# A change to a kernel

A Trainium2 kernel in raw Bass. Each change is traced through the code before it is run; then its result is given, and at the end why.

## The inputs

From the reference program:

~~~python
D_MODEL = 1024
BATCH = 1
SEQ = 256
DEPTH = 1
MEM_LEN = 256
ROPE_THETA = 500000.0
EPS = 1e-6
NEG = -1e30
Q_BLOCK = 128
N_BRANCH = 3
BRANCH_WIDTH = 512
A_HEADS = 8
A_HEAD_DIM = 64
A_ROT = A_HEAD_DIM // 4
IDX_HEADS = 8
IDX_DIM = 64
IDX_ROT = IDX_DIM // 4
TOPK_MAX = 256
B_HEADS = 8
B_NOPE = 64
B_ROPE = 32
B_VDIM = 64
B_QK = B_NOPE + B_ROPE
B_Q_RANK = 384
B_KV_RANK = 256
M_HEADS = 4
M_HEAD_DIM = 128
SPLITS = (
    A_HEADS * A_HEAD_DIM,
    A_HEADS * A_HEAD_DIM,
    A_HEADS * A_HEAD_DIM,
    IDX_HEADS * IDX_DIM,
    IDX_DIM,
    IDX_HEADS,
    BRANCH_WIDTH,
    B_Q_RANK,
    B_KV_RANK,
    B_ROPE,
    BRANCH_WIDTH,
    M_HEADS * M_HEAD_DIM,
    BRANCH_WIDTH,
    N_BRANCH * D_MODEL,
)
D_IN = (4 * A_HEADS * A_HEAD_DIM + IDX_DIM + IDX_HEADS + BRANCH_WIDTH
        + B_Q_RANK + B_KV_RANK + B_ROPE + BRANCH_WIDTH
        + M_HEADS * M_HEAD_DIM + BRANCH_WIDTH + N_BRANCH * D_MODEL)
CHUNK = 64
DA_HEADS = 4
DA_QK_DIM = D_MODEL // 16
def setup_inputs(seed=0):
    out = dict(first_inputs(seed))
    for name, value in second_inputs(seed + 1).items():
        if name != "x":
            out[name + "_2"] = value
    return out
def setup_inputs(seed=0):
    import zlib
    import numpy as np
    out = dict(_drawn_inputs(seed))
    spreads = {}
    factors = {'g_qn_a': 4.446,
     'g_kn_a': 7.616,
     'g_cq': 5.809,
     'g_ckv': 5.054,
     'g_qn_b': 5.232,
     'g_kn_b': 5.168,
     'g_mem': 8.0,
     'g_qn_m': 6.777,
     'g_kn_m': 7.871,
     'da_out_norm_2': 2.77,
     'norm_cross_2': 8.0,
     'norm_mem_2': 4.029,
     'cross_q_norm_2': 8.0,
     'cross_k_norm_2': 5.317,
     'b_group_2': 28.64,
     'b_expert_2': 29.377,
     'gla_out_norm_2': 4.15,
     'norm_ffn_2': 8.0}
    for name, (base, spread) in spreads.items():
        noise = np.random.default_rng([zlib.crc32(name.encode()), seed]).standard_normal(out[name].shape)
        drawn = base * np.exp(spread * noise) if base else spread * noise
        out[name] = __import__('jax').numpy.asarray(drawn.astype(out[name].dtype))
    for name, factor in factors.items():
        out[name] = (out[name] * factor).astype(out[name].dtype)
    return out
~~~

## The kernel

This version passes the check below. Parts that the changes do not touch are left out, as marked.

~~~python
import math
from contextlib import ExitStack
import numpy as np
import concourse.bass as bass
from concourse import mybir
F32 = mybir.dt.float32
I32 = mybir.dt.int32
BF16 = mybir.dt.bfloat16
U32 = mybir.dt.uint32
ALU = mybir.AluOpType
ACT = mybir.ActivationFunctionType
AX_X = mybir.AxisListType.X
P = 128
D = 1024
S = 256
TT = S // P
KD = D // P
# ... lines 18 to 23 left out
N_EXPERTS = 32
N_GROUPS = 4
PER_GROUP = N_EXPERTS // N_GROUPS
D_EXPERT = 512
GROUP = 4
CAP = 128 // GROUP
GROUPS = N_EXPERTS // GROUP
# ... lines 31 to 33 left out
RING = 4
STREAM = 10
IN_QA, IN_KI, IN_ZA, IN_CQ, IN_CKV, IN_ZB, IN_QM, IN_ZM, IN_GATES = 0, 2048, 2120, 2632, 3016, 3304, 3816, 4328, 4840
PJ_QA, PJ_KA, PJ_VA, PJ_QI, PJ_KI, PJ_WI, PJ_CKV, PJ_KR, PJ_CQ, PJ_QM, PJ_W = 0, 512, 1024, 1536, 2048, 2112, 2120, 2376, 2408, 2792, 3304
GC_NORM, GC_MEM, GC_MIX, GC_CROSS, GC_MEM2, GC_CQ, GC_CKV, GC_GATEB, GC_N = 0, 8, 16, 24, 32, 40, 43, 45, 47
GB_A, GB_B, GB_M, GB_DA, GB_DAO, GB_GLAO, GB_X, GB_ROUTE, GB_LAM, GB_N = 0, 128, 320, 576, 704, 832, 960, 1472, 1508, 1764
def two_block_layer(nc, A, out):
    ctx = ExitStack()
    with ctx:
        def sb(name, cols, dt=F32, parts=P):
            return ctx.enter_context(nc.sbuf_tensor(name, [parts, cols], dt))
        def sem(name):
            return ctx.enter_context(nc.semaphore(name))
        ring = sb("ring", RING * SLOT)
        PJ = sb("PJ", 2 * SLOT)
        BIG1 = sb("BIG1", 3072 + 1024 + TT * D)
        ZT = BIG1[:, 0:3072]
        PT = BIG1[:, 3072:4096]
        X = BIG1[:, 4096:6144]
        BIG2 = sb("BIG2", TT * D + 768 + TT * S + KD * S)
        R3 = BIG2[:, 0:2048]
        IX = BIG2[:, 2048:2816]
        SEL = BIG2[:, 2816:3328]
        XT = BIG2[:, 3328:5376]
        R1 = sb("R1", TT * D)
        R2 = sb("R2", KD * S)
        R4 = sb("R4", 1536)
        R5 = sb("R5", 4096)
        SQE = sb("SQE", SLOT)
        ident = sb("ident", P)
        causal = sb("causal", S)
        past = sb("past", P)
# ... lines 66 to 72 stand in the diff
        GC = sb("GC", GC_N)
        GF = sb("GF", KD)
        GB = sb("GB", GB_N)
        pos_i = sb("pos_i", TT, I32)
        trig = PJ[:, 7936:8128]
        iota_i = trig[:, 0:64].bitcast(I32)
        GW = PJ[0:16, 7680:7936]
        GRT = R4[0:16, 0:S]
        WR = R4[:, 0:KD * 36]
        RT = R4[:, 512:1056]
        SQ = SQE[:, 0:2048]
        SME = SQE[:, 2048:4096]
        SM, EX = SME[:, 0:1024], SME[:, 1024:2048]
        GR = EX[0:GC_N, 512:640]
        ROT = PT[:, 0:512]
        MS = sb("MS", 32)
        NW = sb("NW", 4 * 32)
        NWI = sb("NWI", 32, I32)
        RS = sb("RS", 32)
        SMALL = sb("SMALL", 80)
        FLAG = sb("FLAG", 1, I32)
        slots = [ring[:, i * SLOT:(i + 1) * SLOT] for i in range(RING)] + [PJ[:, 0:SLOT], PJ[:, SLOT:2 * SLOT]]
        def v2(t, n=D):
            return t[:, 0:TT * n].rearrange("p (t n) -> p t n", t=TT)
        def kt(ap, k):
            return ap.rearrange("p (k s) -> p k s", k=k)
        X3, R1v, R3v = v2(X), v2(R1), v2(R3)
        ZTv = v2(ZT)
        XT3, R2T = kt(XT[:, :], KD), kt(R2[:, :], KD)
        PJ3 = PJ[:, 0:TT * PJ_W].rearrange("p (t n) -> p t n", t=TT)
        QB = R4[:, :].rearrange("p (t n) -> p t n", t=TT)
        KB = R2[:, 0:1536].rearrange("p (t h d) -> p t h d", t=TT, h=8)
        KNB = R3[:, 0:1024].rearrange("p (t h d) -> p t h d", t=TT, h=8)
        VB = R3[:, 1024:2048].rearrange("p (t h d) -> p t h d", t=TT, h=8)
        CQT, CKVT = kt(R2[:, 0:768], 3), kt(R2[:, 768:1280], 2)
        YT = kt(ZT[:, :], 12)
        QPAD = kt(R5[:, 0:2048], 8)
        KT4 = kt(R5[:, 2048:3072], 4)
        KIT = R5[:, 2048:2304]
        QBT, KBT = kt(R5[:, 0:2048], 8), kt(R5[:, 2048:4096], 8)
        QMT, KMT = kt(R5[:, 0:1024], 4), kt(R5[:, 1024:2048], 4)
# ... lines 114 to 116 left out
        KNZ, KPZ, QLZ = (kt(ZT[:, i * 1024:(i + 1) * 1024], 4) for i in range(3))
        QP, QN, KE = (kt(PJ[:, 5120 + i * 512:5632 + i * 512], 2) for i in range(3))
# ... lines 119 to 121 left out
        LZ, LA, LG_, LSUM = (T[:, i * 512:(i + 1) * 512] for T in (SM, EX) for i in range(2))
# ... lines 123 to 126 left out
        CQ8, CK8 = kt(R5[:, 0:2048], 8), kt(R5[:, 2048:4096], 8)
# ... lines 128 to 146 left out
        M_xt = kt(R1[:, 0:1024], KD)
        M_o, M_gated, M_hid = R2[:, 0:1024], R2[:, 1024:1536], R2[:, 1536:2048]
        M_hidt, M_place = kt(R3[:, 0:512], 4), R3[:, 512:768]
        M_pick, M_gpick = (R3[:, 768 + i * 256:1024 + i * 256].rearrange("p (t n) -> p t n", t=TT) for i in range(2))
        spare = [R5[:, :], SQE[:, :], BIG2[:, 1280:5376], BIG1[:, 2048:6144]]
        OUT = v2(R1)
        ACC = [ctx.enter_context(nc.psum_tensor(f"ACC{i}", [P, 1024], F32)) for i in range(2)]
        AUX = [ctx.enter_context(nc.psum_tensor(f"AUX{i}", [P, 512], F32)) for i in range(4)]
# ... lines 155 to 180 left out
        masked = sem("masked")
        exped = sem("exped")
        normed = sem("normed")
        tanh_ready = sem("tanh_ready")
        merged_ready = sem("merged_ready")
        lambda_dots = sem("lambda_dots")
        lambda_exp = sem("lambda_exp")
        decay_a = sem("decay_a")
        decay_e = sem("decay_e")
        gla_products = sem("gla_products")
        gla_padded = sem("gla_padded")
        mix_ready = sem("mix_ready")
        route_work = sem("route_work")
        route_exp = sem("route_exp")
        route_ready = sem("route_ready")
        rank_ready = sem("rank_ready")
        flag_ready = sem("flag_ready")
        dve_steps = sem("dve_steps")
        act_steps = sem("act_steps")
        pool_steps = sem("pool_steps")
        x_in_sum = sem("x_in_sum")
        moe_landed = [sem(f"moe_landed{i}") for i in range(STREAM)]
        moe_picks = sem("moe_picks")
        moe_gathered = sem("moe_gathered")
        moe_input = sem("moe_input")
        moe_gate = sem("moe_gate")
        moe_up = sem("moe_up")
        moe_tanh = sem("moe_tanh")
        moe_hidden = sem("moe_hidden")
        moe_turned = sem("moe_turned")
# ... lines 211 to 217 stand in the diff
        all_input = sem("all_input")
        all_gate = sem("all_gate")
        all_tanh = sem("all_tanh")
        all_gated = sem("all_gated")
        all_hidden = sem("all_hidden")
# ... lines 223 to 231 stand in the diff
        def cols(w, a, b, k=KD):
            return w.rearrange("(k p) n -> p k n", p=P)[:, 0:k, a:b]
        W1, W2 = A["w_in"][0], A["w_in_2"][0]
        chunks = [
            ("mk", 512, [(0, cols(A["w_mem_kv"][0], 0, 512))]),
            ("mv", 512, [(0, cols(A["w_mem_kv"][0], 512, 1024))]),
            ("cq", 384, [(0, cols(W1, IN_CQ, IN_CQ + 384))]),
            ("small", 360, [(0, cols(W1, IN_KI, IN_KI + 72)), (72, cols(W1, IN_CKV, IN_CKV + 288))]),
            ("qi", 512, [(0, cols(W1, 1536, 2048))]),
            ("uq", 768, [(0, cols(A["w_uq"][0], 0, 768, 3))]),
            ("ukv", 1024, [(0, cols(A["w_ukv"][0], 0, 1024, 2))]),
            ("qa", 512, [(0, cols(W1, 0, 512))]),
            ("ka", 512, [(0, cols(W1, 512, 1024))]),
            ("va", 512, [(0, cols(W1, 1024, 1536))]),
            ("za", 512, [(0, cols(W1, IN_ZA, IN_ZA + 512))]),
            ("zb", 512, [(0, cols(W1, IN_ZB, IN_ZB + 512))]),
            ("qm", 512, [(0, cols(W1, IN_QM, IN_QM + 512))]),
            ("zm", 512, [(0, cols(W1, IN_ZM, IN_ZM + 512))]),
        ]
        for n in range(3):
            for h in range(2):
                chunks.append((f"gate{n}{h}", 512, [(0, cols(W1, IN_GATES + n * D + h * 512, IN_GATES + n * D + h * 512 + 512))]))
            chunks.append((f"wb{n}", 1024, [(0, cols(A["w_branch"][0, n], 0, 1024, 4))]))
        for h in range(2):
# ... lines 256 to 287 left out
        def wait_full(eng, key):
            if key in acc_no:
                n = acc_no[key]
                eng.wait_ge(acc_full[n % 2], n // 2 + 1)
                return ACC[n % 2]
            b, n = aux_no[key]
            eng.wait_ge(aux_full[b], n + 1)
            return AUX[b]
# ... lines 296 to 360 left out
        WG, WU, WD = (A[n][0] for n in ("w_e_gate_2", "w_e_up_2", "w_e_down_2"))
        stream = [slots[4], slots[5]] + [slots[chunk_at[name] % RING] for name in ("wcq0", "wcq1")] + spare[0:2] + [
            slots[chunk_at[name] % RING] for name in ("wco0", "wco1")] + spare[2:4]
        def load_no(g, kind, e):
            return (g * 3 + kind) * GROUP + e
        all_gates, all_down = [kt(stream[i], KD) for i in range(2)], kt(stream[2], 4)
        block = ctx.enter_context(nc.Block())
        @block.tensor
        def _(pe):
            def acc(key):
# ... lines 371 to 374 left out
                return ACC[n % 2], acc_full[n % 2]
            def aux(b, key):
# ... lines 377 to 381 left out
                return AUX[b], aux_full[b]
# ... lines 383 to 441 left out
            def attend(name, a=0, b=None):
                score, value, dims = branches[name]
                U = len(units[name])
                for s in range(a, U + 3 if b is None else b):
# ... lines 446 to 466 left out
                    if s >= 3:
# ... lines 468 to 473 left out
                        for d in range(dims):
                            for j in range(nk // P):
                                first, last = j == 0, j == nk // P - 1
                                if name == "DA":
                                    mm = nc.tensor.matmul(bank[:, 0:P], p[:, j * P:(j + 1) * P], value(j, h, d),
                                                          start=first, stop=last)
                                elif name in ("A", "B"):
                                    for i in range(2):
                                        mm = nc.tensor.matmul(bank[64 * i:64 * i + 64, i * P:(i + 1) * P],
                                                              value(j, h, d)[:, 64 * i:64 * i + 64],
                                                              p[:, j * 256 + i * P:j * 256 + (i + 1) * P],
                                                              start=first, stop=last)
                                else:
                                    mm = nc.tensor.matmul(bank[:, d * 256:(d + 1) * 256], value(j, h, d),
                                                          p[:, j * 256:(j + 1) * 256], start=first, stop=last)
# ... lines 489 to 662 left out
            for t in range(TT):
                bank, full = aux(3, ("gla", t))
                for h in range(4):
                    o = bank[:, h * P:(h + 1) * P]
                    nc.tensor.matmul(o, ATT[:, t, h, :], GV[:, t, h * P:(h + 1) * P], start=True, stop=False,
                                     skip_group_check=True)
                    for c in range(2):
                        if 2 * t + c:
                            mm = nc.tensor.matmul(bank[64 * c:64 * c + 64, h * P:(h + 1) * P],
                                                  QLZ[:, h, t * P + 64 * c:t * P + 64 * c + 64],
                                                  ST[:, 2 * t + c - 1, h // 2, :], start=False, stop=(c == 1),
                                                  skip_group_check=True)
# ... lines 675 to 717 left out
            for t in range(TT):
                bank, full = acc(("wco", t))
                for head in range(4):
# ... lines 721 to 726 left out
                    for h in range(2):
                        wait_chunk(f"wco{h}")
                        for i in (2 * head, 2 * head + 1):
                            mm = nc.tensor.matmul(bank[:, h * 512:(h + 1) * 512], XT3[:, i, t * P:(t + 1) * P],
                                                  slot_of(f"wco{h}")[:, i, :], start=(i == 0), stop=(i == KD - 1),
                                                  skip_group_check=True)
# ... lines 733 to 738 left out
            def start_sum(t):
                wait_drained(pe, ("wco", t))
                for h in range(2):
                    mm = nc.tensor.matmul(ACC[t][:, h * 512:(h + 1) * 512], ident[:, :], X3[:, t, h * 512:(h + 1) * 512],
                                          start=True, stop=False, skip_group_check=True)
                return mm
            for t in range(TT):
                if t:
                    start_sum(0)
                    turn_rows("x3", 4, [1], spread=0)
                wait_turned("x3", [t])
                for i in range(KD):
                    mm = nc.tensor.matmul(bank[:, 36 * t:36 * t + 36], XT3[:, i, t * P:(t + 1) * P], WR3[:, i, :],
                                          start=(i == 0), stop=(i == KD - 1))
            mm.then_inc(full, 1)
            start_sum(1).then_inc(x_in_sum, 1)
            pe.wait_ge(route_ready, 1)
            bank, full = aux(1, "ranks")
            nc.tensor.matmul(bank[:, 0:32], before[:, :], R_sel[:, 0, :], start=True, stop=True)
            nc.tensor.matmul(bank[:, 32:64], before[:, :], R_sel[:, 1, :], start=True, stop=False)
            nc.tensor.matmul(bank[:, 32:64], ones[:, :], R_sel[:, 0, :], start=False, stop=True)
            nc.tensor.matmul(bank[:, 64:96], ones[:, :], R_sel[:, 0, :], start=True, stop=False)
            nc.tensor.matmul(bank[:, 64:96], ones[:, :], R_sel[:, 1, :], start=False, stop=True).then_inc(full, 1)
            def gather():
                for k in range(KD):
                    for t in range(TT):
# ... lines 765 to 773 stand in the diff
                for k in range(KD):
                    for e in range(GROUP):
                        r = slice(CAP * e, CAP * e + CAP)
                        mm = nc.tensor.matmul(bank[r, :], M_xt[:, k, r], w[e][:, k, :], start=(k == 0), stop=(k == KD - 1))
                mm.then_inc(done, 1)
            pe.wait_ge(moe_picks, 1)
            wait_drained(pe, "router")
            wait_drained(pe, "ranks")
            gather()
            for g in range(GROUPS):
                pe.wait_ge(moe_input, g + 1)
                expert_rows(AUX[2], g, 0, moe_gate)
                expert_rows(AUX[3], g, 1, moe_up)
                if g + 1 < GROUPS:
                    pe.wait_ge(moe_picks, g + 2)
                    gather()
                pe.wait_ge(moe_hidden, g + 1)
                for j in range(4):
                    mm = nc.tensor.transpose(AUX[2][:, j * P:(j + 1) * P], M_hid[:, j * P:(j + 1) * P], ident[:, :])
                mm.then_inc(moe_turned, 1)
                for t in range(TT):
                    mm = nc.tensor.transpose(AUX[3][:, t * P:(t + 1) * P], M_gpick[:, t, :], ident[:, :])
# ... lines 796 to 814 stand in the diff
                pe.wait_ge(moe_input, GROUPS)
                for h in range(2):
                    pe.wait_ge(moe_out[h], GROUPS)
                for t in range(TT):
                    for g in range(2):
                        for j, src in enumerate(jobs["x3", t, g]):
                            mm = nc.tensor.transpose(AUX[2 * t + g][:, j * P:(j + 1) * P], src, ident[:, :])
                mm.then_inc(all_rows_turned, 1)
                pe.wait_ge(all_input, 1)
                with pe.Fori(0, N_EXPERTS) as e:
                    for s in range(3):
                        pe.wait_ge(all_landed[s], e * 16 + 16)
                    for t in range(TT):
                        for k in range(KD):
                            nc.tensor.matmul(AUX[0][:, :], XT3[:, k, t * P:(t + 1) * P], all_gates[0][:, k, :],
                                             start=(k == 0), stop=(k == KD - 1))
                        for k in range(KD):
                            mm = nc.tensor.matmul(AUX[1][:, :], XT3[:, k, t * P:(t + 1) * P], all_gates[1][:, k, :],
                                                  start=(k == 0), stop=(k == KD - 1))
                        mm.then_inc(all_gate, 1)
                        pe.wait_ge(all_hidden, e * 2 + t + 1)
                        for j in range(4):
                            mm = nc.tensor.transpose(AUX[2][:, j * P:(j + 1) * P], M_hid[:, j * P:(j + 1) * P], ident[:, :])
                        mm.then_inc(all_turned, 1)
                        pe.wait_ge(all_hidden_t, e * 2 + t + 1)
# ... lines 840 to 853 stand in the diff
            for dst, src in gains:
                sp.dma_start(dst, src).then_inc(gains_landed, 16)
            for c, (name, width, parts) in enumerate(chunks):
                if c >= RING:
                    wait_full(sp, last_job[chunks[c - RING][0]])
                for first, src in parts:
                    k, n = src.shape[1], src.shape[2]
                    dst = slot_of(name)[:, 0:k, first:first + n]
                    sp.dma_start(dst, src).then_inc(slot_landed[c % RING], 16)
                if c == 0:
                    sp.dma_start(X3, rows(A["x"])).then_inc(x_landed, 16)
                if c == RING - 1:
                    for dst, src in small:
                        sp.dma_start(dst, src, allow_slow_non_contiguous=dst.dtype == I32).then_inc(small_landed, 16)
                if name == "wout0":
                    wait_full(sp, ("merged", 1, 1))
                    wait_full(sp, ("merged", 1, 0))
                    sp.dma_start(R1v, rows(A["mem_2"])).then_inc(mem2_landed, 16)
            wait_full(sp, ("mix", 1, 1))
            wait_full(sp, ("mix", 1, 0))
            for name, a, b in (("w_group_2", 0, 4), ("w_expert_2", 4, 36)):
                sp.dma_start(kt(WR, KD)[:, :, a:b], A[name][0].rearrange("(p k) n -> p k n", k=KD)).then_inc(router_landed, 16)
            for g in range(GROUPS):
                for kind, w in enumerate((WG, WU, WD)):
                    for e in range(GROUP):
                        n = load_no(g, kind, e)
                        if n in (2, 3):
                            wait_full(sp, last_job[f"wcq{n - 2}"])
                        elif n == 4:
                            wait_full(sp, ("S", first_unit["C"] + 3))
                            wait_full(sp, ("T", first_unit["C"] + 3))
                        elif n in (6, 7):
                            wait_full(sp, last_job[f"wco{n - 6}"])
                        elif n == 8:
# ... lines 888 to 900 stand in the diff
                    srcs = [w[bass.ds(e, 1), :, :].rearrange("e (p k) n -> p (e k) n", p=P) for w in (WG, WU, WD)]
                    sp.wait_ge(all_gate, e * 2)
                    sp.dma_start(all_gates[0], srcs[0]).then_inc(all_landed[0], 16)
# ... lines 904 to 913 stand in the diff
            def link(ins):
                steps[0] += 1
                ins.then_inc(pool_steps, 1)
                pool.wait_ge(pool_steps, steps[0])
            g = nc.gpsimd
            g.memset(ident[:, :], 0.0)
            g.memset(causal[:, :], 0.0)
            g.memset(past[:, :], 1.0)
# ... lines 922 to 928 stand in the diff
            g.tensor_copy(iota[:, :], iota_i[:, :])
            g.affine_select(out=ident[:, :], in_=ident[:, :], compare_op=ALU.not_equal, fill=1.0, base=0,
                            pattern=[[-1, P]], channel_multiplier=1)
            g.affine_select(out=causal[:, 128:256], in_=causal[:, 128:256], compare_op=ALU.is_ge, fill=NEG, base=0,
                            pattern=[[-1, P]], channel_multiplier=1)
            g.affine_select(out=past[:, :], in_=past[:, :], compare_op=ALU.is_ge, fill=0.0, base=0,
                            pattern=[[1, P]], channel_multiplier=-1)
            g.affine_select(out=future[:, :], in_=future[:, :], compare_op=ALU.is_gt, fill=0.0, base=0,
                            pattern=[[-1, P]], channel_multiplier=1)
            link(g.affine_select(out=before[:, :], in_=before[:, :], compare_op=ALU.is_gt, fill=0.0, base=0,
                                 pattern=[[1, P]], channel_multiplier=-1))
            link(g.memset(past[0:64, 64:128], 0.0))
            link(g.memset(future[64:128, 0:64], 0.0))
            g.tensor_scalar(pref[:, 0:8], iota[:, 0:8], -1.0, 8.0, ALU.mult, ALU.add)
            g.tensor_scalar(pref[:, 8:12], iota[:, 0:4], -1.0, 4.0, ALU.mult, ALU.add).then_inc(consts_ready, 1)
            g.memset(QPAD, 0.0).then_inc(pads_cleared, 1)
            def rope(view, t, off, half, step, groups):
                x = view[:, :, off:off + 2 * half].rearrange("p g (a d) -> p g a d", a=2)
                tab = [trig[:, c + 16 * t:c + 16 * t + 16].rearrange("p (d s) -> p d s", s=step)[:, :, 0]
                       .unsqueeze(1).unsqueeze(1).broadcast_to([P, groups, 2, half]) for c in (160, 128)]
                n = groups * 2 * half
                xc, xs = (ROT[:, i * 256:i * 256 + n].rearrange("p (g a d) -> p g a d", g=groups, a=2) for i in range(2))
                g.tensor_tensor(xc, x, tab[0], ALU.mult)
                link(g.tensor_tensor(xs, x, tab[1], ALU.mult))
                g.tensor_tensor(x[:, :, 0, :], xc[:, :, 0, :], xs[:, :, 1, :], ALU.subtract)
# ... lines 954 to 961 left out
            for t in range(TT):
                for i in range(2):
                    last = g.tensor_copy(EX[:, t * P + 64 * i:t * P + 64 * i + 64], PJ3[:, t, PJ_KI:PJ_KI + 64])
            last.then_inc(roped, 1)
            wait_drained(pool, "ukv0")
            wait_drained(pool, "ukv1")
            for t in range(TT):
                g.tensor_copy(KB[:, t, :, 0:64], KNB[:, t, :, :])
                last = g.tensor_copy(KB[:, t, :, 64:96],
                                     PJ3[:, t, PJ_KR:PJ_KR + 32].unsqueeze(1).broadcast_to([P, 8, 32]))
            last.then_inc(kb_joined, 1)
# ... lines 973 to 985 left out
            link(g.memset(causal[:, 128:256], 0.0))
            g.memset(causal[0:64, 192:256], NEG).then_inc(pads_cleared, 1)
# ... lines 988 to 992 left out
            g.tensor_tensor(QP, kt(GQ, 2), kt(EP, 2), ALU.mult)
            g.tensor_tensor(QN, kt(GQ, 2), kt(EN, 2), ALU.mult)
            g.tensor_tensor(KE, kt(GK, 2), kt(EE, 2), ALU.mult).then_inc(gla_products, 1)
        @block.scalar
        def _(act):
            a_ = nc.scalar
# ... lines 999 to 1003 left out
            def square_rows(n, src, junk, ready, tiles=range(TT)):
                for r in ready:
                    wait_drained(act, r) if r in acc_no else act.wait_ge(*r)
                for t in tiles:
                    last = a_.activation(junk[:, t, :], src[:, t, :], ACT.Square, scale=D ** -0.5,
                                         accum_out=SMALL[:, 64 + t:65 + t])
                last.then_inc(rows_squared, 1)
            sq_calls = [0]
            def square_heads(src, dst, w):
# ... lines 1013 to 1015 left out
                a_.activation(dst, src, ACT.Square, scale=w ** -0.5).then_inc(squares_ready, 1)
            def drain(key, pairs):
                bank = wait_full(act, key)
                for dst, src in pairs:
                    last = a_.activation(dst, src(bank), ACT.Copy)
                last.then_inc(free_sem(key), 1)
# ... lines 1022 to 1032 left out
            def soften(name, a=0, b=None):
                U = len(units[name])
                for s in range(a, U + 2 if b is None else b):
                    if s < U:
# ... lines 1037 to 1040 left out
                        for i in range(2):
                            last = a_.activation(e[:, i, :], e[:, i, :], ACT.Exp, bias=stat(u, 0)[:, i:i + 1],
                                                 accum_out=stat(u, 1)[:, i:i + 1])
                        last.then_inc(exped, 1)
                    if s >= 2:
# ... lines 1046 to 1051 left out
                        a_.activation(buf(PT, u)[:, 0:n], bank[:, 0:n], ACT.Copy).then_inc(free_sem(("T", u)), 1)
# ... lines 1053 to 1057 left out
            a_.activation(trig[:, 128:192], trig[:, 64:128], ACT.Sin).then_inc(trig_ready, 1)
            def drain_mem(key, c):
                bank = wait_full(act, key)
                for t in range(TT):
                    last = a_.activation(R1v[:, t, c:c + 512], bank[:, t * 512:(t + 1) * 512], ACT.Copy,
                                         scale=SMALL[:, 74 + t:75 + t])
                last.then_inc(free_sem(key), 1)
# ... lines 1065 to 1073 left out
            for t in range(TT):
                for j, (c, w) in enumerate(((PJ_CQ, 384), (PJ_CKV, 256))):
                    junk = ((SM[:, 0:384], SM[:, 384:640]), (SM[:, 640:1024], EX[:, 768:1024]))[t][j]
                    last = a_.activation(junk, PJ3[:, t, c:c + w], ACT.Square, scale=w ** -0.5,
                                         accum_out=SMALL[:, 68 + 2 * t + j:69 + 2 * t + j])
            last.then_inc(rows_squared, 1)
# ... lines 1080 to 1095 left out
            for n in range(8):
# ... lines 1097 to 1100 left out
                a_.activation(buf(SM, n)[:, 0:2 * nk], bank[:, 0:2 * nk], ACT.Relu).then_inc(free_sem(("dots", n)), 1)
# ... lines 1102 to 1106 left out
            def tanh_of(key, dst, cols_=lambda b: b[:, :], done=None):
                bank = wait_full(act, key)
                a_.activation(dst, cols_(bank), ACT.Tanh, scale=0.5).then_inc(done or tanh_ready, 1)
# ... lines 1110 to 1147 left out
            a_.activation(GQ, bank[:, 0:512], ACT.Copy, scale=64 ** -0.5)
            a_.activation(GK, bank[:, 512:1024], ACT.Copy).then_inc(free_sem("gqk"), 1)
            bank = wait_full(act, "gate_z")
            for h in range(2):
                last = a_.activation(LZ[:, h * S:(h + 1) * S], bank[:, h * S:(h + 1) * S], ACT.Identity,
                                     bias=GC[:, GC_GATEB + h:GC_GATEB + h + 1])
            last.then_inc(free_sem("gate_z"), 1)
            wait_drained(act, "gate_z")
            link(a_.activation(LA, LZ, ACT.Abs))
            link(a_.activation(LA, LA, ACT.Exp, scale=-1.0))
            a_.activation(LA, LA, ACT.Ln, bias=1.0).then_inc(decay_a, 1)
# ... lines 1159 to 1163 left out
            a_.activation(EP, LC, ACT.Exp)
            a_.activation(EN, LC, ACT.Exp, scale=-1.0)
            a_.activation(EE, LE, ACT.Exp)
            a_.activation(EL, LSUM, ACT.Exp).then_inc(decay_e, 1)
# ... lines 1168 to 1175 left out
            a_.activation(SMALL[:, 50:52], SMALL[:, 48:50], ACT.Exp).then_inc(lambda_exp, 1)
# ... lines 1177 to 1193 left out
                    drain_turned(("mix", t, h), XT3[:, 4 * h:4 * h + 4, :], 4)
            drain("ckv3", by_token(R3v, 512))
            square_heads(R1[:, :], SQ[:, :], 256)
            for t in range(TT):
                square_rows(4, X3, ZTv, [("wo", t)], [t])
            CQN = v2(R2)
            for t in range(TT):
                for h in range(2):
                    key = ("wcq", t, h)
                    bank = wait_full(act, key)
                    square_heads(bank[:, 0:512], SQ[:, t * D + h * 512:t * D + h * 512 + 512], 256)
                    drain(key, [(CQN[:, t, h * 512:(h + 1) * 512], lambda b: b[:, 0:512])])
                if t:
                    for k in range(TT):
                        for h in range(2):
                            drain_turned(("xk", k, h), CK8[:, 4 * h:4 * h + 4, :], 4)
                for h in range(2):
                    drain_turned(("xq", t, h), CQ8[:, 4 * h:4 * h + 4, :], 4)
            soften("C")
            for t in range(TT):
                square_rows(5, X3, ZTv, [("wco", t)], [t])
            act.wait_ge(route_exp, 1)
            a_.activation(R_exp, R_dif, ACT.Exp).then_inc(route_exp, 1)
            for g in range(GROUPS):
                act.wait_ge(moe_gate, g + 1)
# ... lines 1219 to 1235 stand in the diff
            steps = [0]
            def link(ins):
                steps[0] += 1
                ins.then_inc(dve_steps, 1)
                dve.wait_ge(dve_steps, steps[0])
            def rsqrt(n, src):
                x, y, a, b = (NW[:, i * 32:i * 32 + n] for i in range(4))
                link(v.tensor_scalar(x, src, EPS, None, ALU.add))
                link(v.tensor_scalar(NWI[:, 0:n], x.bitcast(I32), 1, None, ALU.logical_shift_right))
                seed = v.tensor_scalar(y.bitcast(I32), NWI[:, 0:n], -1.0, RSQRT_SEED, ALU.mult, ALU.add)
                if n > 1:
                    link(seed)
                if n == 1:
                    link(v.tensor_scalar(a, x, -0.5, None, ALU.mult))
                for k in range(3):
                    if n == 1:
                        link(v.scalar_tensor_tensor(out=b, in0=y, scalar=y, in1=a, op0=ALU.mult, op1=ALU.mult))
                    else:
                        link(v.tensor_tensor(a, y, y, ALU.mult))
                        link(v.scalar_tensor_tensor(out=b, in0=a, scalar=-0.5, in1=x, op0=ALU.mult, op1=ALU.mult))
                    dst = RS[:, 0:n] if k == 2 else y
                    link(v.scalar_tensor_tensor(out=dst, in0=b, scalar=1.5, in1=y, op0=ALU.add, op1=ALU.mult))
            def norm_rows(n, src, dst, squared):
                dve.wait_ge(rows_squared, squared)
# ... lines 1260 to 1295 left out
            def mask_scores(name, u, t, h):
# ... lines 1297 to 1302 left out
                mask = {"A": None if t is None else SEL3[:, t or 0, 0:nk], "B": causal[:, S - nk:S],
                        "DA": causal[:, S - nk:S]}.get(name)
# ... lines 1305 to 1429 left out
            for t in range(TT):
                nk = keys_of(t)
                ins = v.tensor_tensor(IX3[:, t, 0:nk], IX3[:, t, 0:nk], causal[:, S - nk:S], ALU.add)
# ... lines 1433 to 1445 left out
            for t in range(TT):
                nk = keys_of(t)
                ins = v.tensor_tensor(SEL3[:, t, 0:nk], IX3[:, t, 0:nk], causal[:, S - nk:S], ALU.add)
# ... lines 1449 to 1530 left out
            for dst, a, b in ((KNZ, GK, EN), (KPZ, GK, EP), (QLZ, GQ, EL)):
                for i in range(2):
                    r = slice(64 * i, 64 * i + 64)
                    ins = v.tensor_tensor(dst.rearrange("p (h i) q -> p h i q", i=2)[r, :, i, :], kt(a, 2)[r], kt(b, 2)[r],
# ... lines 1535 to 1651 left out
            v.tensor_copy(FLAG[:, :], R_m[:, 0:1]).then_inc(flag_ready, 1)
# ... lines 1653 to 1659 left out
            pl = iota[:, 0:CAP].unsqueeze(1).broadcast_to([P, GROUP, CAP])
            permuted = M_hid.rearrange("q (k p) -> q p k", k=4)
            def picks(dst, t, g):
                return v.tensor_tensor(dst[:, t, :].rearrange("p (e c) -> p e c", e=GROUP), pl,
                                       R_rank[:, t, GROUP * g:GROUP * g + GROUP].unsqueeze(2).broadcast_to([P, GROUP, CAP]),
                                       ALU.is_equal)
            def take_input(g):
                dve.wait_ge(moe_gathered, g + 1)
                for h in range(2):
                    ins = v.tensor_tensor(M_xt[:, 4 * h:4 * h + 4, :], AUX[h][:, :].rearrange("p (k c) -> p k c", k=4),
                                          GF[:, 4 * h:4 * h + 4].unsqueeze(2).broadcast_to([P, 4, P]), ALU.mult)
                ins.then_inc(moe_input, 1)
            picks(M_pick, 0, 0)
            picks(M_pick, 1, 0).then_inc(moe_picks, 1)
            take_input(0)
            for g in range(GROUPS):
                if g:
                    dve.wait_ge(moe_picks_turned, g)
                picks(M_gpick, 0, g)
                link(picks(M_gpick, 1, g))
                for t in range(TT):
                    view = M_gpick[:, t, :].rearrange("p (e c) -> p e c", e=GROUP)
                    ins = v.tensor_tensor(view, view, R_gate[:, t, GROUP * g:GROUP * g + GROUP].unsqueeze(2).broadcast_to(
                        [P, GROUP, CAP]), ALU.mult)
                if g + 1 < GROUPS:
                    picks(M_pick, 0, g + 1)
                    picks(M_pick, 1, g + 1).then_inc(moe_picks, 1)
                dve.wait_ge(moe_tanh, g + 1)
                link(v.scalar_tensor_tensor(out=M_gated, in0=M_gated, scalar=1.0, in1=AUX[2][:, :], op0=ALU.add, op1=ALU.mult))
                dve.wait_ge(moe_up, g + 1)
                v.scalar_tensor_tensor(out=permuted, in0=M_gated.rearrange("q (p k) -> q p k", k=4), scalar=0.5,
                                       in1=AUX[3][:, :].rearrange("q (p k) -> q p k", k=4), op0=ALU.mult,
                                       op1=ALU.mult).then_inc(moe_hidden, 1)
                if g + 1 < GROUPS:
# ... lines 1694 to 1701 stand in the diff
                    for h in range(2):
                        ins = v.tensor_tensor(XT3[:, 4 * h:4 * h + 4, t * P:(t + 1) * P],
                                              AUX[2 * t + h][:, :].rearrange("p (k q) -> p k q", k=4),
                                              GF[:, 4 * h:4 * h + 4].unsqueeze(2).broadcast_to([P, 4, P]), ALU.mult)
                ins.then_inc(all_input, 1)
                with dve.Fori(0, N_EXPERTS) as e:
                    for t in range(TT):
                        dve.wait_ge(all_tanh, e * 2 + t + 1)
                        v.scalar_tensor_tensor(out=M_gated, in0=M_gated, scalar=1.0, in1=AUX[0][:, :], op0=ALU.add,
                                               op1=ALU.mult).then_inc(all_gated, 1)
                        dve.wait_ge(all_gated, e * 2 + t + 1)
                        v.scalar_tensor_tensor(out=permuted, in0=M_gated.rearrange("q (p k) -> q p k", k=4),
                                               scalar=R_over[:, t, bass.ds(e, 1)],
                                               in1=AUX[1][:, :].rearrange("q (p k) -> q p k", k=4),
# ... lines 1716 to 1723 stand in the diff
        "gla_gate_w_2", "gla_gate_b_2", "gla_out_norm_2", "w_o_2", "norm_cross_2", "norm_mem_2", "w_cq_2", "w_ckv_2",
        "cross_q_norm_2", "cross_k_norm_2", "w_co_2", "norm_ffn_2", "w_group_2", "b_group_2", "w_expert_2", "b_expert_2",
        "w_e_gate_2", "w_e_up_2", "w_e_down_2"]
def kernel(**inputs):
    import numpy as _np
    import concourse.bacc as _bacc
    from concourse import mybir as _mybir
    from concourse.bass_utils import run_bass_kernel_spmd as _run
    nc = _bacc.Bacc("TRN2", target_bir_lowering=False, num_devices=1)
    arrays, args = {}, {}
    for name in _INS:
        a = _np.ascontiguousarray(inputs[name])
        arrays[f"in_{name}_dram"] = a
        args[name] = nc.dram_tensor(f"in_{name}_dram", a.shape, _mybir.dt.from_np(a.dtype), kind="ExternalInput").ap()
    out = nc.dram_tensor("out_0_dram", (1, S, D), F32, kind="ExternalOutput").ap()
    two_block_layer(nc, args, out)
    r = _run(nc, [arrays], core_ids=[0])
    return r.results[0]["out_0_dram"]
~~~

## The check

Each version is built for the chip and then run in the instruction-level simulator with its race detector on. The run must end, and the outputs must be finite and agree with the reference within bounds. A version can fail by a data race, a semaphore race, a deadlock, NaN or inf, wrong values, a read of memory that it has not written, or a refusal by the build. The simulator fills memory that was never written with NaN and refuses most reads of bytes that still belong to an earlier tile.

## Change 1, to the kernel above

~~~diff
--- before.py
+++ after.py
@@ -66,7 +66,6 @@
         future = sb("future", P)
         before = sb("before", P)
         ones = sb("ones", P)
-        zeros = sb("zeros", P)
         iota = sb("iota", 64)
         pref = sb("pref", 16)
         freq = sb("freq", 16)
@@ -211,7 +210,7 @@
         moe_picks_turned = sem("moe_picks_turned")
         moe_hidden_t = sem("moe_hidden_t")
         moe_picks_t = sem("moe_picks_t")
-        moe_down = sem("moe_down")
+        moe_down = [sem(f"moe_down{h}") for h in range(2)]
         moe_out = [sem(f"moe_out{h}") for h in range(2)]
         all_landed = [sem(f"all_landed{i}") for i in range(3)]
         all_rows_turned = sem("all_rows_turned")
@@ -223,9 +222,8 @@
         all_turned = sem("all_turned")
         all_hidden_t = sem("all_hidden_t")
         all_added = sem("all_added")
-        y_done = sem("y_done")
-        out_ready = sem("out_ready")
-        out_ready2 = sem("out_ready2")
+        y_done = [sem(f"y_done{h}") for h in range(2)]
+        out_ready = [sem(f"out_ready{t}") for t in range(TT)]
         router_landed = sem("router_landed")
         stored = sem("stored")
         rows = lambda ap: ap[0].rearrange("(t p) n -> p t n", p=P)
@@ -765,9 +763,9 @@
                         mm = nc.tensor.matmul(AUX[k // 4][:, (k % 4) * P:(k % 4 + 1) * P], ZTv[:, t, k * P:(k + 1) * P],
                                               M_pick[:, t, :], start=(t == 0), stop=(t == TT - 1))
                 mm.then_inc(moe_gathered, 1)
-            def wait_weights(g, kind, e):
+            def wait_weights(g, kind, e, piece=1):
                 n = load_no(g, kind, e)
-                pe.wait_ge(moe_landed[n % STREAM], 16 * (n // STREAM + 1))
+                pe.wait_ge(moe_landed[n % STREAM], 16 * (n // STREAM + piece))
                 return stream[n % STREAM]
             def expert_rows(bank, g, kind, done):
                 w = [kt(wait_weights(g, kind, e), KD) for e in range(GROUP)]
@@ -796,19 +794,24 @@
                 mm.then_inc(moe_picks_turned, 1)
                 pe.wait_ge(moe_hidden_t, g + 1)
                 pe.wait_ge(moe_picks_t, g + 1)
-                w = [kt(wait_weights(g, 2, e), 4) for e in range(GROUP)]
+                pieces = 4 if g == GROUPS - 1 else 1
                 for k in range(4):
+                    w = [kt(wait_weights(g, 2, e, min(k + 1, pieces)), 4) for e in range(GROUP)]
                     for h in range(2):
                         for e in range(GROUP):
                             r = slice(CAP * e, CAP * e + CAP)
                             mm = nc.tensor.matmul(AUX[2 + h][r, :], M_hidt[:, k, r], w[e][:, k, h * 512:(h + 1) * 512],
                                                   start=(k == 0), stop=(k == 3))
-                mm.then_inc(moe_down, 1)
+                        if k == 3:
+                            mm.then_inc(moe_down[h], 1)
                 for h in range(2):
                     pe.wait_ge(moe_out[h], g + 1)
                     for t in range(TT):
-                        nc.tensor.matmul(ACC[t][:, h * 512:(h + 1) * 512], M_place[:, t * P:(t + 1) * P],
-                                         M_o[:, h * 512:(h + 1) * 512], start=False, stop=False, skip_group_check=True)
+                        last = g == GROUPS - 1
+                        mm = nc.tensor.matmul(ACC[t][:, h * 512:(h + 1) * 512], M_place[:, t * P:(t + 1) * P],
+                                              M_o[:, h * 512:(h + 1) * 512], start=False, stop=last, skip_group_check=True)
+                        if last:
+                            mm.then_inc(y_done[h], 1)
             pe.wait_ge(flag_ready, 1)
             fullest = pe.value_load(FLAG[0:1, 0:1])
             with pe.If(fullest > CAP):
@@ -840,14 +843,9 @@
                         for k in range(4):
                             for h in range(2):
                                 mm = nc.tensor.matmul(ACC[t][:, h * 512:(h + 1) * 512], M_hidt[:, k, :],
-                                                      all_down[:, k, h * 512:(h + 1) * 512], start=False, stop=False,
+                                                      all_down[:, k, h * 512:(h + 1) * 512], start=False, stop=(k == 3),
                                                       skip_group_check=True)
                         mm.then_inc(all_added, 1)
-            for t in range(TT):
-                for h in range(2):
-                    mm = nc.tensor.matmul(ACC[t][:, h * 512:(h + 1) * 512], zeros[:, 0:64].bitcast(BF16),
-                                          causal[:, :].bitcast(BF16), start=False, stop=True, skip_group_check=True)
-            mm.then_inc(y_done, 1)
         @block.sync
         def _(sp):
             sp.dma_start(R1v, rows(A["mem"])).then_inc(mem_landed, 16)
@@ -888,13 +886,20 @@
                             sp.wait_ge(x_in_sum, 1)
                         elif n >= STREAM:
                             before_g, before_kind = (n - STREAM) // GROUP // 3, (n - STREAM) // GROUP % 3
-                            sp.wait_ge((moe_gate, moe_up, moe_down)[before_kind], before_g + 1)
-                        sp.dma_start(stream[n % STREAM], w[g * GROUP + e].rearrange("(p k) n -> p (k n)", p=P)).then_inc(
-                            moe_landed[n % STREAM], 16)
+                            sp.wait_ge((moe_gate, moe_up, moe_down[1])[before_kind], before_g + 1)
+                        if (g, kind) != (GROUPS - 1, 2):
+                            sp.dma_start(stream[n % STREAM], w[g * GROUP + e].rearrange("(p k) n -> p (k n)", p=P)).then_inc(
+                                moe_landed[n % STREAM], 16)
+            for k in range(4):
+                for e in range(GROUP):
+                    n = load_no(GROUPS - 1, 2, e)
+                    sp.dma_start(kt(stream[n % STREAM], 4)[:, k, :],
+                                 WD[(GROUPS - 1) * GROUP + e].rearrange("(p k) n -> p k n", p=P)[:, k, :]).then_inc(
+                        moe_landed[n % STREAM], 16)
             sp.wait_ge(flag_ready, 1)
             fullest = sp.value_load(FLAG[0:1, 0:1])
             with sp.If(fullest > CAP):
-                sp.wait_ge(moe_down, GROUPS)
+                sp.wait_ge(moe_down[1], GROUPS)
                 for w, dst, landed in ((WG, all_gates[0], 0), (WU, all_gates[1], 1), (WD, all_down, 2)):
                     sp.dma_start(dst, w[0].rearrange("(p k) n -> p k n", p=P)).then_inc(all_landed[landed], 16)
                 with sp.Fori(1, N_EXPERTS) as e:
@@ -904,10 +909,12 @@
                     sp.dma_start(all_gates[1], srcs[1]).then_inc(all_landed[1], 16)
                     sp.wait_ge(all_added, e * 2)
                     sp.dma_start(all_down, srcs[2]).then_inc(all_landed[2], 16)
-            for t in range(TT):
-                sp.wait_ge((out_ready, out_ready2)[t], 1)
-                sp.dma_start(out[0, t * P:(t + 1) * P, :], OUT[:, t, :]).then_inc(stored, 16)
-            sp.wait_ge(stored, 16 * TT)
+            for h in range(2):
+                for t in range(TT):
+                    sp.wait_ge(out_ready[t], h + 1)
+                    sp.dma_start(out[0, t * P:(t + 1) * P, h * 512:(h + 1) * 512],
+                                 OUT[:, t, h * 512:(h + 1) * 512]).then_inc(stored, 16)
+            sp.wait_ge(stored, 32 * TT)
         @block.gpsimd
         def _(pool):
             steps = [0]
@@ -922,7 +929,6 @@
             g.memset(future[:, :], 1.0)
             g.memset(before[:, :], 1.0)
             g.memset(ones[:, :], 1.0)
-            g.memset(zeros[:, :], 0.0)
             for j in range(16):
                 g.memset(freq[:, j:j + 1], float(np.float32(THETA) ** np.float32(-j / 16)))
             link(g.iota(iota_i[:, :], pattern=[[1, 64]], base=0, channel_multiplier=0))
@@ -1219,17 +1225,21 @@
                 a_.activation(M_gated, AUX[2][:, :], ACT.Tanh, scale=0.5).then_inc(moe_tanh, 1)
                 act.wait_ge(moe_picks_turned, g + 1)
                 a_.activation(M_place, AUX[3][:, 0:256], ACT.Copy).then_inc(moe_picks_t, 1)
-                act.wait_ge(moe_down, g + 1)
-                for h in range(2):
+                if g == 0:
+                    act.wait_ge(flag_ready, 1)
+                    fullest = act.value_load(FLAG[0:1, 0:1])
+                for h in range(2 if g < GROUPS - 1 else 1):
+                    act.wait_ge(moe_down[h], g + 1)
                     a_.activation(M_o[:, h * 512:(h + 1) * 512], AUX[2 + h][:, :], ACT.Copy).then_inc(moe_out[h], 1)
-            act.wait_ge(flag_ready, 1)
-            fullest = act.value_load(FLAG[0:1, 0:1])
             with act.If(fullest > CAP):
                 with act.Fori(0, N_EXPERTS * TT) as u:
                     act.wait_ge(all_gate, u + 1)
                     a_.activation(M_gated, AUX[0][:, :], ACT.Tanh, scale=0.5).then_inc(all_tanh, 1)
-            act.wait_ge(y_done, 1)
-            a_.activation(OUT[:, 1, :], ACC[1][:, :], ACT.Copy).then_inc(out_ready2, 1)
+                act.wait_ge(all_added, N_EXPERTS * TT)
+            for h in range(2):
+                act.wait_ge(y_done[h], 1)
+                a_.activation(OUT[:, 0, h * 512:(h + 1) * 512], ACC[0][:, h * 512:(h + 1) * 512],
+                              ACT.Copy).then_inc(out_ready[0], 1)
         @block.vector
         def _(dve):
             v = nc.vector
@@ -1694,8 +1704,11 @@
                     take_input(g + 1)
                 dve.wait_ge(moe_turned, g + 1)
                 v.tensor_copy(M_hidt, AUX[2][:, :].rearrange("p (k c) -> p k c", k=4)).then_inc(moe_hidden_t, 1)
-            dve.wait_ge(flag_ready, 1)
-            fullest = dve.value_load(FLAG[0:1, 0:1])
+                if g == 0:
+                    dve.wait_ge(flag_ready, 1)
+                    fullest = dve.value_load(FLAG[0:1, 0:1])
+            dve.wait_ge(moe_down[1], GROUPS)
+            v.tensor_copy(M_o[:, 512:1024], AUX[3][:, :]).then_inc(moe_out[1], 1)
             with dve.If(fullest > CAP):
                 dve.wait_ge(all_rows_turned, 1)
                 for t in range(TT):
@@ -1716,8 +1729,10 @@
                                                op0=ALU.mult, op1=ALU.mult).then_inc(all_hidden, 1)
                         dve.wait_ge(all_turned, e * 2 + t + 1)
                         v.tensor_copy(M_hidt, AUX[2][:, :].rearrange("p (k c) -> p k c", k=4)).then_inc(all_hidden_t, 1)
-            dve.wait_ge(y_done, 1)
-            v.tensor_copy(OUT[:, 0, :], ACC[0][:, :]).then_inc(out_ready, 1)
+                dve.wait_ge(all_added, N_EXPERTS * TT)
+            for h in range(2):
+                dve.wait_ge(y_done[h], 2)
+                v.tensor_copy(OUT[:, 1, h * 512:(h + 1) * 512], ACC[1][:, h * 512:(h + 1) * 512]).then_inc(out_ready[1], 1)
 _INS = ["x", "mem", "positions", "g_norm", "w_in", "g_qn_a", "g_kn_a", "g_cq", "g_ckv", "w_uq", "w_ukv", "g_qn_b",
         "g_kn_b", "g_mem", "w_mem_kv", "g_qn_m", "g_kn_m", "w_branch", "w_out", "mem_2", "norm_mix_2", "w_in_2",
         "da_q_norm_2", "da_k_norm_2", "lambda_q1_2", "lambda_k1_2", "lambda_q2_2", "lambda_k2_2", "da_out_norm_2",
~~~

### Trace

1. The diff, hunk by hunk.
 - `zeros` (128 columns) goes.
 - `moe_down` becomes two semaphores. `y_done` becomes two, indexed by h. `out_ready` becomes two, indexed by t, and `out_ready2` goes.
 - `wait_weights` gains `piece`, giving the wait value `16 * (n // STREAM + piece)`.
 - The down projection re-waits per k, with `pieces = 4` in group 7, and signals `moe_down[h]` separately.
 - The placing matmuls of group 7 take `stop=True` and increment `y_done[h]`.
 - The fallback matmuls stop at k == 3. The closing zero matmuls go.
 - SP leaves group 7's down loads out of the main loop and issues 16 quarter loads. Stores become four half-row stores.
 - Pool loses the `zeros` memset.
 - ACT reads FLAG in group 0, copies only h = 0 in group 7, and drains ACC[0].
 - DVE reads FLAG in group 0, copies AUX[3] to `M_o[:, 512:1024]`, and drains ACC[1].

2. Names and space. The one printed reader of `zeros` was the closing matmul, which goes with it. Other readers could only be in left-out lines. SBUF shrinks by 512 B per partition. Semaphores grow by two (`moe_down` +1, `y_done` +1, `out_ready` 0).

3. Split `moe_down`. For k = 3, the h = 0 matmuls finish and `moe_down[0]` rises, then h = 1 writes AUX[3] while ACT reads AUX[2]. Those are different banks. The Trainium skill's TensorE page says matmuls start and complete in program order, so each increment covers its half. SP waits on `moe_down[1]`, the later half, so all four weight slots have been read before reuse.

4. Does `moe_out[1]` mix increments from two engines? ACT gives 1..7 for groups 0..6; DVE gives the eighth. DVE first meets `dve.wait_ge(moe_down[1], GROUPS)`. PE reaches that eighth increment only after `pe.wait_ge(moe_out[h], g + 1)` with g = 6, so the seven have arrived. The same chain puts group 6's reads of `M_o` before DVE's write. DVE may read PSUM at fp32 and write SBUF, so the copy is legal. ACT's h = 0 copy touches other columns and another bank.

5. Final sum. In group 7, PE waits `moe_out[0]` >= 8 and writes ACC[0] columns 0:512, giving `y_done[0]` = 1, then ACC[1], giving 2. ACT needs 1 and reads ACC[0]; DVE needs 2 and reads ACC[1]. While they drain h = 0, PE writes columns 512:1024, which are the other banks of both tensors. Both increments come from one in-order engine. The flag `stop` has no effect on data, so losing the zero matmuls changes no value.

6. OUT aliasing. `OUT[:, 0, :]` is R1 columns 0:1024, the same bytes as `M_xt`. Its last reader is `expert_rows` in group 7, before `y_done` on PE. M_o lies in R2. That overlap is closed.

7. Fallback. If `fullest > CAP`, `y_done` has already risen before the extra adds. Could ACC be drained early? Both ACT and DVE hold `wait_ge(all_added, N_EXPERTS * TT)` inside their If. PE increments once per e and t, 32 * 2 = 64, after both halves. FLAG is read after `flag_ready` on each engine, and DVE increments that before its MoE loop, so the earlier wait in group 0 cannot form a cycle. PE's rewrites of AUX[0..3] follow `moe_input` 8 and `moe_out[h]` 8, which cover DVE's new AUX[3] read.

8. Stores. `out_ready[t]` reaches 1 and 2. SP issues h0t0, h0t1, h1t0, h1t1, and waits 32 * 2 = 64 = 4 * 16, the total of all of them.

9. Quarter loads, shape and reuse. `load_no(7, 2, e)` = 92 + e, so 92..95 take slots 2, 3, 4, 5. Each slot is 4096 columns; `kt(stream, 4)[:, k, :]` is 1024 columns, matching WD rows p * 4 + k as the whole load did. The reuse waits stay in the main loop: for n = 92 and 93, (82, 83) // 4 = 20 gives group 6, kind 2, `moe_down[1]` >= 7; for 94 and 95, 21 gives group 7, kind 0, `moe_gate` >= 8. WAR is covered.

10. Quarter loads, counting. Slot 2 earlier took loads 2, 12, ..., 82: nine loads, 144. Group 7 waits for n = 92 are 16 * (9 + piece): 160 at k = 0, 176 at k = 1, 192 at k = 2, 208 at k = 3. Slot 5 (n = 95) also has nine earlier loads, 5..85, so its values match.

11. Does 160 mean quarter 0 has landed? SP issues
 `for k in range(4): for e in range(GROUP): ... .then_inc(moe_landed[n % STREAM], 16)`
 with no wait between k = 0 and k = 1 for the same slot. Four DMAs on one semaphore can be in flight. The Trainium skill's DMA page says the 16 counts come from up to 16 engines finishing independently, that completion is not FIFO per issuing engine, and that with two DMAs on one semaphore `sem >= 16(k+1)` can pass before DMA k has landed. Here, 12 increments of quarter 0 plus 4 of quarter 1 give 160. PE then reads `w[e][:, 0, ...]` while part of it is unlanded.

12. Does something else order this? The shared SP queue does not, by the same page. Only the wait of 208 equals the total and is sound; 160, 176 and 192 can be met by different increments. Earlier moe loads had a single load in flight per slot, because the next one waited for PE's readers. `stored` waits for its total. This is the first printed partial wait over unserialised DMAs.

13. Ranking. No certain wrong value, hang or build refusal appears. The partial waits on `moe_landed[2..5]` are reached in group 7 whichever way the flag goes. The fault is in the semaphore protocol first, with the read of unlanded weights as its consequence. A simulator that treated one queue's completions as ordered could let it through. The forecast is a semaphore race on those waits.

Verdict before the run: it fails with a semaphore race (chance of passing: 30 in 100).

### Result

The version failed with a semaphore race.

~~~text
SemaphoreRace: PE (I-3016) waits for semaphore $159 moe_landed2 >= 160, which can be met by SP (I-3480) (incremented it to 160) and also by SP (I-3492) (incremented it to 208): on hardware the wait may pass after either.
~~~

## Trying a fix

Step 11 found it: PE's `moe_landed2 >= 160` is the k = 0 wait, and SP's increments to 160 and 208 are load 92's first and last quarters. Each quarter needs its own count; one semaphore per k, awaited at its total, supplies that for all four slots.

~~~diff
--- before.py
+++ after.py
@@ -212,4 +212,5 @@
         moe_picks_t = sem("moe_picks_t")
         moe_down = [sem(f"moe_down{h}") for h in range(2)]
+        moe_quarter = [sem(f"moe_quarter{k}") for k in range(4)]
         moe_out = [sem(f"moe_out{h}") for h in range(2)]
         all_landed = [sem(f"all_landed{i}") for i in range(3)]
@@ -764,7 +765,10 @@
                                               M_pick[:, t, :], start=(t == 0), stop=(t == TT - 1))
                 mm.then_inc(moe_gathered, 1)
-            def wait_weights(g, kind, e, piece=1):
+            def wait_weights(g, kind, e, piece=None):
                 n = load_no(g, kind, e)
-                pe.wait_ge(moe_landed[n % STREAM], 16 * (n // STREAM + piece))
+                if piece is None:
+                    pe.wait_ge(moe_landed[n % STREAM], 16 * (n // STREAM + 1))
+                else:
+                    pe.wait_ge(moe_quarter[piece], 16 * GROUP)
                 return stream[n % STREAM]
             def expert_rows(bank, g, kind, done):
@@ -795,7 +799,6 @@
                 pe.wait_ge(moe_hidden_t, g + 1)
                 pe.wait_ge(moe_picks_t, g + 1)
-                pieces = 4 if g == GROUPS - 1 else 1
                 for k in range(4):
-                    w = [kt(wait_weights(g, 2, e, min(k + 1, pieces)), 4) for e in range(GROUP)]
+                    w = [kt(wait_weights(g, 2, e, k if g == GROUPS - 1 else None), 4) for e in range(GROUP)]
                     for h in range(2):
                         for e in range(GROUP):
@@ -896,5 +899,5 @@
                     sp.dma_start(kt(stream[n % STREAM], 4)[:, k, :],
                                  WD[(GROUPS - 1) * GROUP + e].rearrange("(p k) n -> p k n", p=P)[:, k, :]).then_inc(
-                        moe_landed[n % STREAM], 16)
+                        moe_quarter[k], 16)
             sp.wait_ge(flag_ready, 1)
             fullest = sp.value_load(FLAG[0:1, 0:1])
~~~

Each `moe_quarter[k]` gets exactly four increments of 16, and PE waits for 64, the total, so no subset of the loads can satisfy it. The waits of SP before slot reuse stay in place, and earlier loads keep their counts, up to 144 in slot 2. The patch adds four semaphores; by the number $159 for `moe_landed2` there is likely room. A fault in the split drain or the FLAG reads could still have been hidden. Chance of passing: 86 in 100.

The patched version passed the check.

The run confirms that the wait which the detector named is gone and that no second fault shows in the check; the patched version was not run on a chip. The patch cures the fault: each wait of 64 needs all four increments of its quarter. PE already waited for all four experts at each k, so no overlap is given up. The split drain and the early FLAG reads passed with it, but no run tested them alone.

## Why change 1 failed

The deciding rule is on the Trainium skill's DMA page: a DMA's engines finish independently, so increments of a later DMA can fill an earlier DMA's count. An uncounted increment is safe if it is ordered after the wait or after the increments that the wait counted, and the later quarters were ordered after neither. Before the change each down weight came as one load, and SP's reuse waits kept the next load of its slot behind PE's reads. By the page's rule a chip could be harmed as well: PE could read quarter 0 before it has landed (not run).

The trace in hindsight. The forecast was right, and by the true cause. Steps 10 and 11 decided it, and their counts hold on recounting. Step 13's doubt, that a simulator might treat one queue's completions as ordered, is settled by the message. Step 12's "first printed partial wait" is limited to printed lines, since some waits for other loads are left out. Step 2 leaves other readers of `zeros` to left-out lines. The split `y_done`, `moe_out[1]` and the half-row stores of steps 4, 5 and 8 stand in the patched version, which passed.

To carry over. Where several DMAs share a semaphore, as when one load is split so that a consumer can start early, check each wait below their total; it is sound only if every increment that it does not count is ordered after the wait or after the increments that it counts. Where that order is missing, one cure is to give the pieces that each wait needs a semaphore of their own and to wait for its total.
